# A change to a kernel

A Trainium2 kernel in Tile. Each change is traced through the code before it is run; then its result is given, and at the end why.

## The inputs

From the reference program:

~~~python
D_MODEL = 1024
BATCH = 1
SEQ = 1024
DEPTH = 1
GRID_W = 64
CTX_LEN = 256
HG_DK = 128
HG_WIDTH = D_MODEL // 2
HG_HEADS = HG_WIDTH // HG_DK
HG_CHUNK = 64
SC_WIDTH = D_MODEL // 4
SC_TAPS = 3
SG_WIDTH = D_MODEL // 4
SG_HEADS = 4
SG_HEAD_DIM = SG_WIDTH // SG_HEADS
SG_CHUNK = 128
MIX_WIDTH = HG_WIDTH + SC_WIDTH + SG_WIDTH
HG_STATE_COLS = 3 * HG_WIDTH
IN_COLS = 5 * HG_WIDTH + 3 * SC_WIDTH + 2 * SG_WIDTH
D_FF = 2816
N_MOD = 6
ALPHA = (2 * DEPTH) ** 0.25
BETA = (8 * DEPTH) ** -0.25
EPS = 1e-6
TINY = 1e-30
O_Q = 3 * HG_WIDTH
O_G = 4 * HG_WIDTH
O_SC = 5 * HG_WIDTH
O_SG = O_SC + 3 * SC_WIDTH
kernel_name = 'hybrid_hgrn2_shortconv_chunkmlp_dit'
F32 = jnp.float32
_first_inputs = setup_inputs
_narrow_inputs = setup_inputs
~~~

The reference program's inputs, by name, type and shape:

~~~text
x: float32 [1, 1024, 1024]
c: float32 [1, 1024]
ctx: float32 [1, 256, 1024]
c_ctx: float32 [1024]
ada_w: float32 [1, 1024, 6144]
ada_b: float32 [1, 6144]
w_in: float32 [1, 1024, 3840]
hg_lb: float32 [1, 2, 512]
hg_norm_g: float32 [1, 128]
sc_conv_w: float32 [1, 3, 256]
sg_ln_g: float32 [1, 256]
sg_ln_b: float32 [1, 256]
sg_w: float32 [1, 4, 128, 128]
sg_b: float32 [1, 4, 128]
w_out: float32 [1, 1024, 1024]
ln1_g: float32 [1, 1024]
ln1_b: float32 [1, 1024]
ffn_up: float32 [1, 1024, 5632]
ffn_conv_w: float32 [1, 3, 3, 2816]
ffn_conv_b: float32 [1, 2816]
ffn_down: float32 [1, 2816, 1024]
ln2_g: float32 [1, 1024]
ln2_b: float32 [1, 1024]
~~~

## The kernel

This version passes the check below. Parts that the changes do not touch are left out, as marked.

~~~python
from contextlib import ExitStack
import concourse.bass as bass
import concourse.tile as tile
from concourse import mybir
from concourse.masks import make_identity
F32 = mybir.dt.float32
F32R = mybir.dt.float32r
I32 = mybir.dt.int32
U8 = mybir.dt.uint8
AF = mybir.ActivationFunctionType
ALU = mybir.AluOpType
PSUM = bass.MemoryType.PSUM
DRAM = bass.MemoryType.DRAM
P = 128
T = 1024
D = 1024
TC = 256
KT = 8
NT = 8
DFF = 2816
FT = 22
H = 4
ALPHA = 2.0 ** 0.25
# ... lines 24 to 26 left out
ROWS, COLS = 16, 64
C_ADAB = 0
C_LB = 48
C_NG = 56
C_SCW = 57
C_CW = 63
C_CB = 63 + 9 * FT
C_N = C_CB + FT
# ... lines 35 to 40 stand in the diff
    def name(self, s):
        self.n += 1
        return f"{s}{self.n}"
    def S(self, shape=(1024,), dt=F32, nm="s"):
        return self.sp.tile([P, *shape], dt, tag="S", name=self.name(nm))
    def Wt(self, shape=(1024,), dt=F32R, nm="w"):
        return self.wp.tile([P, *shape], dt, tag="W", bufs=6, name=self.name(nm))
    def Rt(self, shape=(512,), nm="r"):
        return self.wp.tile([P, *shape], F32, tag="R", bufs=self.NR, name=self.name(nm))
    def bank(self, tag="A", shape=(512,)):
        return self.pp.tile([P, *shape], F32, tag=tag, bufs=4, name=self.name("ps" + tag))
    def small(self, shape, dt=F32, nm="sm", bufs=4):
        return self.cp.tile([P, *shape], dt, tag=nm, bufs=bufs, name=self.name(nm))
    def split(self, src, hi, lo):
        nc = self.nc
        nc.scalar.copy(hi, src)
        nc.vector.tensor_tensor(out=lo, in0=src, in1=hi.bitcast(F32), op=ALU.subtract)
    def load_unit(self, src, shape):
        hi, lo = self.Wt(shape, nm="wh"), self.Wt(shape, nm="wl")
        n = shape[0] // 2
        for i in range(2):
            c = slice(i * n, (i + 1) * n)
# ... lines 63 to 69 stand in the diff
    def mm3(self, out, lh, ll, rh, rl, first, last):
        mm = self.nc.tensor.matmul
        mm(out, lh, rh, start=first, stop=False)
        mm(out, lh, rl, start=False, stop=False)
        mm(out, ll, rh, start=False, stop=last)
    def rsqrt(self, y, v, n):
        nc = self.nc
        t = self.small([n], nm="nwt")
        yi = y.bitcast(I32)
        nc.vector.tensor_scalar(out=yi, in0=v.bitcast(I32), scalar1=1, scalar2=None, op0=ALU.logical_shift_right)
        nc.vector.tensor_scalar(out=yi, in0=yi, scalar1=-1, scalar2=0x5F3759DF, op0=ALU.mult, op1=ALU.add)
        for _ in range(3):
            nc.vector.tensor_tensor(out=t, in0=v, in1=y, op=ALU.mult)
            nc.vector.scalar_tensor_tensor(out=t, in0=t, scalar=-0.5, in1=y, op0=ALU.mult, op1=ALU.mult)
            nc.vector.scalar_tensor_tensor(out=y, in0=t, scalar=1.5, in1=y, op0=ALU.add, op1=ALU.mult)
    def ln_stats(self, tiles, tag):
        nc = self.nc
        n = len(tiles)
        mv = self.small([n, 2], nm=f"mv{tag}", bufs=2)
        for j, x in enumerate(tiles):
            st = self.small([2, 6], nm="bnst")
            for c in range(2):
                nc.vector.bn_stats(out=st[:, c, :], in_=x[:, c * 512:(c + 1) * 512])
            nc.vector.bn_aggr(out=mv[:, j, :], in_=st)
        ve = self.small([n], nm=f"ve{tag}", bufs=2)
        rs = self.small([n], nm=f"rs{tag}", bufs=2)
# ... lines 96 to 98 left out
    def normalise(self, dst, x, mv, rs, j):
        self.nc.vector.tensor_scalar(out=dst, in0=x, scalar1=mv[:, j, 0:1], scalar2=rs[:, j:j + 1],
                                     op0=ALU.subtract, op1=ALU.mult)
    def ada_col(self, j, sc, dst, tiles):
        nc = self.nc
        acc = self.small([2], nm="adaacc")
        n = D // len(tiles)
        for i, t in enumerate(tiles):
            nc.vector.tensor_tensor_reduce(out=t, in0=t, in1=sc[:, i * n:(i + 1) * n], scale=1.0,
                                           scalar=0.0 if i == 0 else acc[:, 0:1],
                                           op0=ALU.mult, op1=ALU.add, accum_out=acc[:, i:i + 1])
        acc = acc[:, len(tiles) - 1:len(tiles)]
        if (j // 8) in (1, 4):
            nc.vector.tensor_scalar(out=dst, in0=acc, scalar1=self.par[:, C_ADAB + j:C_ADAB + j + 1],
                                    scalar2=1.0, op0=ALU.add, op1=ALU.add)
        else:
            nc.vector.tensor_tensor(out=dst, in0=acc, in1=self.par[:, C_ADAB + j:C_ADAB + j + 1], op=ALU.add)
    def ada_load(self, j):
        ts = []
        for i in range(2):
            t = self.Rt()
            self.nc.sync.dma_start(t, self.a["ada"][j][:, i * 512:(i + 1) * 512])
            ts.append(t)
        return ts
    def build(self):
        tc, nc, a = self.tc, self.nc, self.a
        self.NR = 4
        with ExitStack() as ctx:
            self.cp = ctx.enter_context(tc.tile_pool(name="const", bufs=1))
            self.wp = ctx.enter_context(tc.tile_pool(name="wts", bufs=1))
            self.pp = ctx.enter_context(tc.tile_pool(name="psum", bufs=4, space=PSUM))
            self.dp = ctx.enter_context(tc.tile_pool(name="dram", bufs=1, space=DRAM))
            self.xnew = [self.dp.tile([P, D], F32, name=f"xnew{t}") for t in range(NT)]
            right = dict(side="right", reuse_waits="tile")
# ... lines 133 to 174 stand in the diff
        make_identity(nc, self.ident)
        self.ones = cp.tile([P, P], F32, name="ones")
        nc.gpsimd.memset(self.ones, 1.0)
        self.par = cp.tile([P, C_N], F32, name="par")
        nc.sync.dma_start(self.par, a["par"])
        self.mods = cp.tile([P, 48], F32, name="mods")
        self.cmods = cp.tile([P, 16], F32, name="cmods")
        self.s0 = cp.tile([P, H, 2, P], F32, name="s0")
        self.masks = cp.tile([P, 7, P], U8, name="masks")
        tmp = pool.tile([P, 4, P], I32, name="masktmp")
        ii, x, y = tmp[:, 0, :], tmp[:, 1, :], tmp[:, 2, :]
# ... lines 186 to 192 left out
        lb = self.par[:, C_LB:C_LB + 8]
        e = self.small([8], nm="lbe", bufs=1)
        r = self.small([8], nm="lbr", bufs=1)
        mx = self.small([8], nm="lbm", bufs=1)
        nc.vector.tensor_copy(mx, lb)
        nc.vector.tensor_tensor(out=e, in0=lb, in1=mx, op=ALU.subtract)
        nc.scalar.activation(e, e, AF.Exp)
        nc.vector.reciprocal(r, e)
        nc.vector.tensor_tensor(out=e, in0=e, in1=r, op=ALU.mult)
        self.lb = cp.tile([P, 8], F32, name="lb")
# ... lines 203 to 257 stand in the diff
            s = slice(g * 512, (g + 1) * 512)
            for kt in range(KT):
                self.mm3(banks[g], hi[:, kt, :], lo[:, kt, :], self.xh[kt][:, s], self.xl[kt][:, s], kt == 0, kt == KT - 1)
    def unit(self, ct):
        return self.load_unit(self.a["win"][ct], (KT, P))
    def proj(self, ct, tag="A"):
        u = self.unit(ct)
        b = [self.bank(tag) for _ in range(2)]
        self.proj_fm(u, b)
        return b
    def unit_tm(self, src):
        return [self.load_unit(src[i], (4, 256)) for i in range(2)]
    def proj_tm(self, src, xh, xl, ntt, evac):
        u = self.unit_tm(src)
        for t in range(ntt):
            if t % 2 == 0:
                b = self.bank("A", (2, 256))
            for kt in range(KT):
                hi, lo = u[kt // 4]
                lh, ll = xh(kt, t), xl(kt, t)
                self.mm3(b[:, t % 2, :], lh, ll, hi[:, kt % 4, :], lo[:, kt % 4, :],
                         kt == 0 and t % 2 == 0, kt == KT - 1 and t % 2 == 1)
            if t % 2 == 1:
                evac(t // 2, b)
# ... lines 282 to 319 stand in the diff
        self.proj_tm(self.a["wi"][i], xh, xl, NT,
                     lambda t2, b: self.nc.scalar.copy(vt[:, 2 * t2:2 * t2 + 2, :], b))
        return vt
    def scan_prep(self, s, h, zf, zb, zq):
        nc = self.nc
# ... lines 325 to 347 stand in the diff
        kq, F, Q, KD = s["kq"], s["F"], s["Q"], s["KD"]
        PT = s["PT"].rearrange("p (c t) -> p c t", t=P)
        for g in range(2):
            b = self.bank("B", (4, P))
            for c in range(4):
                t = slice((g * 4 + c) * P, (g * 4 + c + 1) * P)
                nc.tensor.matmul(b[:, c, :], KD[:, t], Q[:, t], start=c == 0, stop=c == 3)
            nc.scalar.copy(PT[:, g * 4:g * 4 + 4, :], b)
        for l in range(7):
            B = 1 << l
            n = T // (2 * B)
            A = self.S(nm="A")
            nc.scalar.copy(A.rearrange("p (n h b) -> p n h b", h=2, b=B),
                           strided(kq, 0, [[2 * B, n], [T + B, 2], [1, B]]))
            for g in range(2):
                b = self.bank("B", (4, P))
                for c in range(4):
                    t0 = (g * 4 + c) * P
                    nc.tensor.matmul(b[:, c, :], A[:, t0:t0 + P],
                                     strided(kq, 3 * T + t0, [[2 * B, P // (2 * B)], [B - T, 2], [1, B]]),
                                     start=c == 0, stop=c == 3)
                m = self.masks[:, l, :].rearrange("p (o t) -> p o t", o=1).broadcast_to([P, 4, P])
                nc.vector.copy_predicated(PT[:, g * 4:g * 4 + 4, :], m, b)
            fwd = strided(kq, 0, [[2 * T + B, 2], [2 * B, n], [1, B]])
            nc.vector.tensor_tensor(out=fwd, in0=fwd, in1=strided(F[0], B, [[-B, 2], [2 * B, n], [0, B]]), op=ALU.mult)
            bwd = strided(kq, T + B, [[2 * T - B, 2], [2 * B, n], [1, B]])
# ... lines 374 to 377 left out
    def scan_states(self, s, h, vt):
        nc = self.nc
        kq, F, PT = s["kq"], s["F"], s["PT"].rearrange("p (c t) -> p c t", t=P)
        hv = slice((h % 2) * P, (h % 2 + 1) * P)
        st = []
        for d in range(2):
# ... lines 384 to 397 left out
            order = range(NT) if d == 0 else range(NT - 1, -1, -1)
# ... lines 399 to 407 left out
        O = self.S((NT, P), nm="O")
        OSQ = self.S((NT, P), nm="OSQ")
        for g in range(2):
# ... lines 411 to 418 left out
            nc.scalar.activation(OSQ[:, g * 4:g * 4 + 4, :], O[:, g * 4:g * 4 + 4, :], AF.Square)
        b = self.bank("B", (8,))
        for c in range(NT):
            nc.tensor.matmul(b[:, c:c + 1], OSQ[:, c, :], self.ones[:, 0:1], start=c == 0, stop=c == NT - 1)
        ms, r = self.small([8], nm="rms", bufs=2), self.small([8], nm="rmr", bufs=2)
        nc.vector.tensor_scalar(out=ms, in0=b, scalar1=1.0 / P, scalar2=EPS, op0=ALU.mult, op1=ALU.add)
        self.rsqrt(r, ms, 8)
        b = self.pp.tile([8, P], F32, tag="B", bufs=4, name=self.name("rT"))
        nc.tensor.transpose(b, r, self.ident)
        rT = self.small([P], nm="diag", bufs=1)[0:8]
        nc.vector.tensor_copy(rT, b)
        for g in range(2):
            b = self.bank("B", (4, P))
            for c in range(4):
                k = g * 4 + c
                nc.tensor.matmul(b[:, c, :], self.ident[0:8, k:k + 1].broadcast_to([8, P]), rT, start=c == 0, stop=c == 3)
            o = O[:, g * 4:g * 4 + 4, :]
            nc.vector.tensor_tensor(out=o, in0=o, in1=b, op=ALU.mult)
        return O.rearrange("p c t -> p (c t)")
    def gate_head(self, O, h):
        nc = self.nc
        z = self.proj(16 + h)
        G = self.S(nm="G")
        for g in range(2):
            c = slice(g * 512, (g + 1) * 512)
# ... lines 444 to 453 stand in the diff
        xt = []
        for t in range(2):
            x = self.S(nm="ctx")
            nc.sync.dma_start(x, a["ctx"][t * P:(t + 1) * P])
            xt.append(x)
# ... lines 459 to 477 stand in the diff
                         lambda kt, t: cl[kt // 4][:, kt % 4, t * P:(t + 1) * P], 2,
                         lambda t2, b, i=i: nc.scalar.copy(vc[:, :, i * 256:(i + 1) * 256], b))
        for h in range(H):
            fk = self.S((2, 2, TC), nm="cfk")
            b = self.bank("A", (2, TC))
            for d in range(2):
                hi, lo = self.unit((1 + d) * 4 + h)
                for kt in range(KT):
                    self.mm3(b[:, d, :], hi[:, kt, :], lo[:, kt, :], ch[kt // 4][:, kt % 4, :], cl[kt // 4][:, kt % 4, :],
                             kt == 0 and d == 0, kt == KT - 1 and d == 1)
            nc.scalar.activation(fk[:, 0], b, AF.Sigmoid)
            nc.scalar.activation(fk[:, 1], b, AF.Sigmoid, scale=-1.0)
            dk = self.S((2, 512), nm="dk")
            dec = dk[:, 0, :].rearrange("p (d t) -> p d t", t=TC)
            for d in range(2):
                lb, oml = self.lb[:, d * 4 + h:d * 4 + h + 1], self.oml[:, d * 4 + h:d * 4 + h + 1]
# ... lines 494 to 500 stand in the diff
                    o = strided(dk, n - 1, [[-1, n]])
                    i0 = strided(fk, n, [[-1, n]])
                else:
                    nc.vector.memset(dec[:, 1, 0:1], 1.0)
                    o = strided(dk, TC + 1, [[1, n]])
                    i0 = strided(fk, TC, [[1, n]])
                nc.vector.tensor_tensor_scan(o, i0, i0, 1.0, ALU.mult, ALU.bypass)
                nc.vector.tensor_tensor(out=k, in0=k, in1=dec[:, d, :], op=ALU.mult)
            tp = self.bank("B", (4, P))
            for d in range(2):
                for j in range(2):
                    nc.tensor.transpose(tp[:, d * 2 + j, :], fk[:, 1, d, j * P:(j + 1) * P], self.ident)
            kt_ = dk[:, 1, :].rearrange("p (j k) -> p j k", k=P)
            nc.scalar.copy(kt_, tp)
            sp = self.bank("B", (2, P))
# ... lines 516 to 519 left out
            nc.scalar.copy(self.s0[:, h], sp)
    def short_conv(self):
        nc = self.nc
        res = []
        for f in range(2):
            y, cc, o = self.S(nm="scy"), self.S(nm="scc"), self.S(nm="sco")
            zc, zh = self.proj(22 + f), self.proj(24 + f)
            for g in range(2):
                s = slice(g * 512, (g + 1) * 512)
                nc.scalar.copy(cc[:, s], zc[g])
                nc.vector.tensor_tensor(out=y[:, s], in0=cc[:, s], in1=zh[g], op=ALU.mult)
            w = [self.par[:, C_SCW + f * 3 + i:C_SCW + f * 3 + i + 1] for i in range(3)]
            nc.scalar.activation(o, y, AF.Identity, scale=w[1])
            nc.vector.scalar_tensor_tensor(out=o[:, 1:T], in0=y[:, 0:T - 1], scalar=w[0], in1=o[:, 1:T], op0=ALU.mult, op1=ALU.add)
            nc.vector.scalar_tensor_tensor(out=o[:, 0:T - 1], in0=y[:, 1:T], scalar=w[2], in1=o[:, 0:T - 1], op0=ALU.mult, op1=ALU.add)
            zb = self.proj(20 + f)
            for g in range(2):
                s = slice(g * 512, (g + 1) * 512)
                nc.vector.tensor_tensor(out=o[:, s], in0=o[:, s], in1=zb[g], op=ALU.mult)
            res.append(o)
        return res
    def spatial_gate(self):
        nc, a = self.nc, self.a
        rows = self.S((2, 512), nm="sgrow")
# ... lines 544 to 551 left out
        xh, xl = self.x_tm()
        self.proj_tm(a["wv"], xh, xl, NT, lambda t2, b: nc.scalar.copy(VS[t2 // 2][:, (t2 % 2) * 2:(t2 % 2) * 2 + 2, :], b))
        sq = self.S((4, 256), nm="sgsq")
        for i in range(2):
            v = VS[i].rearrange("p t (h c) -> p (t h) c", c=64)
            q = sq.rearrange("p t (h c) -> p (t h) c", c=64)
            m, ve, rs = (self.small([16], nm=f"sg{x}", bufs=1) for x in "mvr")
            nc.vector.tensor_reduce(out=m, in_=v, axis=mybir.AxisListType.X, op=ALU.add)
            nc.vector.tensor_scalar(out=m, in0=m, scalar1=1.0 / 64, scalar2=None, op0=ALU.mult)
            bc = lambda x: x.rearrange("p (n o) -> p n o", o=1).broadcast_to([P, 16, 64])
            nc.vector.tensor_tensor(out=v, in0=v, in1=bc(m), op=ALU.subtract)
            nc.scalar.activation(q, v, AF.Square)
            nc.vector.tensor_reduce(out=ve, in_=q, axis=mybir.AxisListType.X, op=ALU.add)
            nc.vector.tensor_scalar(out=ve, in0=ve, scalar1=1.0 / 64, scalar2=EPS, op0=ALU.mult, op1=ALU.add)
            self.rsqrt(rs, ve, 16)
            nc.vector.tensor_tensor(out=v, in0=v, in1=bc(rs), op=ALU.mult)
            for j, op in ((0, ALU.mult), (1, ALU.add)):
                r = rows[:, j:j + 1, 0:256].broadcast_to([P, 4, 256])
                nc.vector.tensor_tensor(out=VS[i], in0=VS[i], in1=r, op=op)
        res = []
        for p in range(2):
            zu = self.proj(26 + p)
            o = self.S((NT, P), nm="sgo")
            for g in range(2):
                b = self.bank("B", (4, P))
                for c in range(4):
                    for hh in range(2):
                        hd = p * 2 + hh
                        nc.tensor.matmul(b[hh * 64:(hh + 1) * 64, c, :], VS[g][:, c, hd * 64:(hd + 1) * 64], wsb[:, hd, :],
                                         start=c == 0, stop=c == 3)
                og = o[:, g * 4:g * 4 + 4, :]
                nc.vector.tensor_tensor(out=og, in0=b, in1=wsb[:, 4 + p:5 + p, :].broadcast_to([P, 4, P]), op=ALU.add)
                nc.vector.tensor_tensor(out=og, in0=og, in1=zu[g].rearrange("p (c t) -> p c t", t=P), op=ALU.mult)
            res.append(o.rearrange("p c t -> p (c t)"))
        return res
    def gate_row(self, m):
        nc = self.nc
        row = self.Wt((D,), F32, nm="gate")
        for g in range(2):
            b = self.bank("B", (4, P))
            for j in range(4):
                k = g * 4 + j
                dg = self.small([P], nm="diag", bufs=1)
                nc.vector.tensor_scalar(out=dg, in0=self.ident, scalar1=self.mods[:, m * 8 + k:m * 8 + k + 1], scalar2=None, op0=ALU.mult)
                nc.tensor.matmul(b[:, j, :], self.ones, dg, start=j == 0, stop=j == 3)
            nc.scalar.copy(row[:, g * 512:(g + 1) * 512], b.rearrange("p c t -> p (c t)"))
        return row
    def row(self, name):
# ... lines 600 to 629 stand in the diff
                self.split(self.mix[kt][:, t * P:(t + 1) * P], mh[:, kt, :], ml[:, kt, :])
            banks = [self.bank("A") for _ in range(2)]
            for c in range(2):
# ... lines 633 to 648 stand in the diff
            for j in range(4):
                kt = q * 4 + j
                nc.tensor.transpose(tp[:, j, :], xn[:, kt * P:(kt + 1) * P], self.ident)
            for j in range(4):
                kt = q * 4 + j
                nc.scalar.activation(xn[:, kt * P:(kt + 1) * P], tp[:, j, :], AF.Identity,
                                     scale=self.mods[:, 32 + kt:33 + kt], bias=self.mods[:, 24 + kt:25 + kt])
            for j2 in range(2):
                k2 = q * 2 + j2
                v = xn[:, k2 * 256:(k2 + 1) * 256].rearrange("p (k t) -> p k t", t=P)
                self.split(v, self.x2[k2][0][g][:, :, c], self.x2[k2][1][g][:, :, c])
    def ffn_up(self, up):
        nc, a = self.nc, self.a
        for f in range(FT):
            h = self.h[f]
            asb = up.tile([P, T], F32, tag="a", bufs=2, name=self.name("a"))
            za = self.proj2(a["wup"][f], "A")
            cw = lambda i, j: self.par[:, C_CW + f * 9 + i * 3 + j:C_CW + f * 9 + i * 3 + j + 1]
            for g in range(2):
                s = slice(g * 512, (g + 1) * 512)
                nc.scalar.activation(h[:, s], za[g], AF.Identity, scale=cw(1, 1), bias=self.par[:, C_CB + f:C_CB + f + 1])
                nc.scalar.copy(asb[:, s], za[g])
            a3, h3 = (x.rearrange("p (r c) -> p r c", c=COLS) for x in (asb, h))
            for i in range(3):
                for j in range(3):
# ... lines 674 to 679 left out
                    nc.vector.scalar_tensor_tensor(out=o, in0=a3[:, r0 + di:r1 + di, c0 + dj:c1 + dj], scalar=cw(i, j), in1=o,
                                                   op0=ALU.mult, op1=ALU.add)
            nc.scalar.activation(h, h, AF.Gelu)
            zg = self.proj2(a["wup"][FT + f], "B")
            for g in range(2):
                s = slice(g * 512, (g + 1) * 512)
                nc.vector.tensor_tensor(out=h[:, s], in0=h[:, s], in1=zg[g], op=ALU.mult)
    def proj2(self, src, tag):
        hi, lo = self.load_unit(src, (KT, P))
        banks = [self.bank(tag) for _ in range(2)]
        for g in range(2):
            for kt in range(KT):
                xh, xl = (self.x2[kt // 2][p][g][:, kt % 2, :] for p in range(2))
                self.mm3(banks[g], hi[:, kt, :], lo[:, kt, :], xh, xl, kt == 0, kt == KT - 1)
# ... lines 694 to 701 stand in the diff
            def work(t, f, hh, wh, wl):
                s = slice(t * P, (t + 1) * P)
                for c in range(2):
# ... lines 705 to 731 stand in the diff
    c = np.ascontiguousarray
    w = x["w_in"][0]
    fm = w.reshape(KT, P, 30, P).transpose(2, 1, 0, 3)
    tm = lambda m: c(m.reshape(2, 4, P, -1, 256).transpose(3, 0, 2, 1, 4))
    up = x["ffn_up"][0].reshape(KT, P, 2 * FT, P).transpose(2, 1, 0, 3)
    w0 = np.stack([w[:, o:o + P].reshape(KT, P, P) for o in (512, 1024, 1536)], axis=2).reshape(KT, P, 384)
    col = lambda v: v.reshape(-1, P).T
    cw = x["ffn_conv_w"][0].reshape(9, FT, P).transpose(2, 1, 0).reshape(P, 9 * FT)
# ... lines 740 to 742 left out
    r = dict(
        x=x["x"][0], c=x["c"].reshape(1, D), ctx=x["ctx"][0], c_ctx=x["c_ctx"].reshape(1, D),
        ada=x["ada_w"][0].T.reshape(48, P, D), par=par, win=fm, w0=w0, wi=tm(w[:, 0:512]), wv=tm(w[:, 3584:3840])[0],
        sg_w=x["sg_w"][0].transpose(2, 0, 1), sg_b=x["sg_b"][0], sg_ln_g=x["sg_ln_g"].reshape(1, 256),
        sg_ln_b=x["sg_ln_b"].reshape(1, 256), w_out=x["w_out"][0], wup=up, w_down=x["ffn_down"][0],
        ln1_g=x["ln1_g"].reshape(1, D), ln1_b=x["ln1_b"].reshape(1, D),
        ln2_g=x["ln2_g"].reshape(1, D), ln2_b=x["ln2_b"].reshape(1, D))
# ... lines 750 to 764 left out
~~~

## The check

Each version is built for the chip and then run in the instruction-level simulator with its race detector on. The run must end, and the outputs must be finite and agree with the reference within bounds. A version can fail by a data race, a semaphore race, a deadlock, NaN or inf, wrong values, a read of memory that it has not written, or a refusal by the build. The simulator fills memory that was never written with NaN and refuses most reads of bytes that still belong to an earlier tile. Tile gives a tile its slot at its first write; tiles of one tag take their slots in the order in which the code first writes them, while other ready work may be reordered; a deadlock over slots is found when the kernel is built.

## Change 1, to the kernel above

~~~diff
--- before.py
+++ after.py
@@ -35,6 +35,7 @@
 def strided(t, off, dims):
     return bass.AP(t.tensor, t.offset + off, [list(t.ap[0])] + [list(d) for d in dims])
 class Builder:
+    AHEAD = 1200
     def __init__(self, tc, a, out):
         self.tc, self.nc, self.a, self.out = tc, tc.nc, a, out
         self.n = 0
@@ -63,7 +64,7 @@
             self.load_split(src[:, c], hi[:, c], lo[:, c], (n, shape[1]))
         return hi, lo
     def load_split(self, src, hi, lo, shape=(512,)):
-        with self.tc.high_priority():
+        with self.tc.high_priority(self.AHEAD):
             raw = self.Rt(shape)
             self.nc.sync.dma_start(raw, src)
             self.split(raw, hi, lo)
@@ -133,42 +134,41 @@
             left = dict(side="left", reuse_waits="tile")
             with tc.tile_pool(name="tmp", bufs=1, **left) as pool:
                 self.consts(pool)
+            self.kp = ctx.enter_context(tc.tile_pool(name="scan", bufs=1, **left))
             with ExitStack() as mid:
                 self.sp = mid.enter_context(tc.tile_pool(name="s", bufs=15, **right))
                 with tc.tile_pool(name="xm", bufs=1, **left) as xp:
                     self.xh = [xp.tile([P, T], F32R, name=f"xh{k}") for k in range(KT)]
                     self.xl = [xp.tile([P, T], F32R, name=f"xl{k}") for k in range(KT)]
-                    with tc.tile_pool(name="start", bufs=1, **left) as st:
-                        z0 = self.startup(st)
-                    with tc.tile_pool(name="scan", bufs=1, **left) as kp:
-                        self.kp = kp
-                        self.mixers(z0)
-                self.x2p = tc.tile_pool(name="xm2a", bufs=1, **left)
-                x2p = self.x2p.__enter__()
-                self.x2 = [[[None] * 2 for _ in range(2)] for _ in range(4)]
-                for k2 in range(4):
-                    for p in range(2):
-                        self.x2[k2][p][0] = x2p.tile([P, 2, 512], F32R, name=f"x2_{k2}{p}0")
+                    self.mixers(self.startup())
+                x2p = tc.tile_pool(name="xm2a", bufs=1, **left)
+                self.alloc_x2(x2p.__enter__(), 0)
                 with tc.tile_pool(name="wout", bufs=1, **left) as op:
                     self.out_proj(op)
             x2q = tc.tile_pool(name="xm2b", bufs=1, **left)
-            x2p2 = x2q.__enter__()
-            for k2 in range(4):
-                for p in range(2):
-                    self.x2[k2][p][1] = x2p2.tile([P, 2, 512], F32R, name=f"x2_{k2}{p}1")
+            self.alloc_x2(x2q.__enter__(), 1)
             with tc.tile_pool(name="ln1b", bufs=1, **left) as lp:
                 for t in range(4, 8):
-                    xn = lp.tile([P, D], F32, tag="xn", bufs=2, name=self.name("xn"))
+                    xn = lp.tile([P, D], F32, tag="xn", bufs=3, name=self.name("xn"))
                     nc.sync.dma_start(xn, self.xnew[t])
                     self.modulate2(lp, xn, t)
             with tc.tile_pool(name="h", bufs=1, **right) as hp:
-                self.h = [hp.tile([P, T], F32, name=f"h{f}") for f in range(FT)]
+                hk = [self.kp.tile([P, 4, T], F32, tag="kq", bufs=2, name=f"hk{i}") for i in range(2)]
+                hk.append(self.kp.tile([P, 2, T], F32, tag="vt", bufs=1, name="hk2"))
+                self.h = [hk[f // 4][:, f % 4, :] for f in range(10)]
+                self.h += [hp.tile([P, T], F32, name=f"h{f}") for f in range(10, FT)]
                 with tc.tile_pool(name="up", bufs=1, **left) as up:
                     self.ffn_up(up)
                 x2q.__exit__(None, None, None)
-                self.x2p.__exit__(None, None, None)
+                x2p.__exit__(None, None, None)
                 with tc.tile_pool(name="down", bufs=1, **left) as dn:
                     self.ffn_down(dn)
+    def alloc_x2(self, pool, g):
+        if g == 0:
+            self.x2 = [[[None] * 2 for _ in range(2)] for _ in range(4)]
+        for k2 in range(4):
+            for p in range(2):
+                self.x2[k2][p][g] = pool.tile([P, 2, 512], F32R, name=f"x2_{k2}{p}{g}")
     def consts(self, pool):
         nc, a, cp = self.nc, self.a, self.cp
         self.ident = cp.tile([P, P], F32, name="ident")
@@ -203,55 +203,70 @@
         self.oml = cp.tile([P, 8], F32, name="oml")
         nc.vector.tensor_tensor(out=self.lb, in0=e, in1=e, op=ALU.subtract)
         nc.vector.tensor_scalar(out=self.oml, in0=self.lb, scalar1=-1.0, scalar2=1.0, op0=ALU.mult, op1=ALU.add)
-    def startup(self, st):
+    def startup(self):
         nc, a, tc = self.nc, self.a, self.tc
-        xt = []
         self.sc = self.S(nm="silc")
         nc.sync.dma_start(self.sc, a["c"].broadcast_to([P, D]))
-        for t in range(NT):
-            x = self.S(nm="x")
-            nc.sync.dma_start(x, a["x"][t * P:(t + 1) * P])
-            xt.append(x)
-        sg = st.tile([P, D], F32, tag="v", bufs=2, name="sg")
+        xt = [self.S(nm="x") for _ in range(NT)]
+        for t in range(4):
+            nc.sync.dma_start(xt[t], a["x"][t * P:(t + 1) * P])
+        adat = self.kp.tile([P, 4, D], F32, tag="kq", bufs=2, name="adat")
+        misc = self.kp.tile([P, 4, T], F32, tag="kq", bufs=2, name="misc")
+        w0 = self.kp.tile([P, 4, 512], F32R, tag="vt", bufs=1, name="w0")
+        sg = misc[:, 0, :]
+        vs = [misc[:, 1, i * 512:(i + 1) * 512] for i in range(2)]
         nc.scalar.activation(sg, self.sc, AF.Sigmoid)
         nc.vector.tensor_tensor(out=self.sc, in0=self.sc, in1=sg, op=ALU.mult)
-        for g in range(2):
+        def norm(g):
             mv, rs = self.ln_stats(xt[4 * g:4 * g + 4], "x")
+            nm = self.small([4], nm="nmr", bufs=2)
+            nc.vector.scalar_tensor_tensor(out=nm, in0=mv[:, :, 0], scalar=-1.0, in1=rs, op0=ALU.mult, op1=ALU.mult)
             for j in range(4):
-                self.normalise(xt[4 * g + j], xt[4 * g + j], mv, rs, j)
-        acc = [[self.bank("A") for _ in range(2)], [self.bank("A") for _ in range(2)],
-               [self.bank("B") for _ in range(2)]]
+                x = xt[4 * g + j]
+                nc.scalar.activation(x, x, AF.Identity, scale=rs[:, j:j + 1], bias=nm[:, j:j + 1])
+        def load(kt):
+            ada = []
+            for m in range(2):
+                t = adat[:, (2 * kt + m) % 4, :]
+                nc.sync.dma_start(t, a["ada"][m * 8 + kt])
+                ada.append(t)
+            raw = misc[:, 2 + kt % 2, 0:384]
+            nc.sync.dma_start(raw, a["w0"][kt])
+            return ada, raw
+        def prep(ada, raw):
+            for m in range(2):
+                self.ada_col(m * 8 + kt, self.sc, self.mods[:, m * 8 + kt:m * 8 + kt + 1], [ada[m]])
+            wh, wl = (w0[:, kt % 2 * 2 + i, 0:384] for i in range(2))
+            self.split(raw, wh, wl)
+            return wh, wl
+        acc = [[self.bank("A"), None], [self.bank("A"), None], [self.bank("A"), None]]
+        def products(kt, g, wh, wl):
+            self.to_feature_major(vs[(2 * kt + g) % 2], xt, kt, self.mods[:, 8 + kt:9 + kt], self.mods[:, kt:kt + 1],
+                                  self.xh[kt], self.xl[kt], g)
+            s = slice(g * 512, (g + 1) * 512)
+            for i in range(3):
+                c = slice(i * P, (i + 1) * P)
+                self.mm3(acc[i][g], wh[:, c], wl[:, c], self.xh[kt][:, s], self.xl[kt][:, s], kt == 0, kt == KT - 1)
+        norm(0)
         for kt in range(KT):
-            for m in range(2):
-                t = st.tile([P, D], F32, tag="ada", bufs=4, name=self.name("ada"))
-                nc.sync.dma_start(t, a["ada"][m * 8 + kt])
-                self.ada_col(m * 8 + kt, self.sc, self.mods[:, m * 8 + kt:m * 8 + kt + 1], [t])
-            raw = st.tile([P, 384], F32, tag="wr", bufs=3, name=self.name("wr"))
-            nc.sync.dma_start(raw, a["w0"][kt])
-            wh = st.tile([P, 384], F32R, tag="wh", bufs=3, name=self.name("w0h"))
-            wl = st.tile([P, 384], F32R, tag="wl", bufs=3, name=self.name("w0l"))
-            self.split(raw, wh, wl)
-            self.to_feature_major(st, xt, kt, self.mods[:, 8 + kt:9 + kt], self.mods[:, kt:kt + 1],
-                                  self.xh[kt], self.xl[kt], T)
-            for g in range(2):
-                s = slice(g * 512, (g + 1) * 512)
-                for i in range(3):
-                    c = slice(i * P, (i + 1) * P)
-                    self.mm3(acc[i][g], wh[:, c], wl[:, c], self.xh[kt][:, s], self.xl[kt][:, s], kt == 0, kt == KT - 1)
+            ar = load(kt)
+            w = prep(*ar)
+            products(kt, 0, *w)
+            if kt == 0:
+                for t in range(4, 8):
+                    nc.sync.dma_start(xt[t], a["x"][t * P:(t + 1) * P])
+                norm(1)
+                acc[0][1], acc[1][1], acc[2][1] = self.bank("A"), self.bank("B"), self.bank("B")
+            products(kt, 1, *w)
         return acc
-    def to_feature_major(self, pool, xt, kt, scale, shift, hi, lo, n):
-        nc = self.nc
-        v = pool.tile([P, n], F32, tag="v", bufs=2, name=self.name("v"))
-        per = 512 // P
-        for g in range(0, n // P, per):
-            m = min(per, n // P - g)
-            tp = self.bank("B")
-            for j in range(m):
-                nc.tensor.transpose(tp[:, j * P:(j + 1) * P], xt[g + j][:, kt * P:(kt + 1) * P], self.ident)
-            s = slice(g * P, (g + m) * P)
-            nc.scalar.activation(v[:, s], tp[:, :m * P], AF.Identity, scale=scale, bias=shift)
-            nc.scalar.copy(hi[:, s], v[:, s])
-            nc.vector.tensor_tensor(out=lo[:, s], in0=v[:, s], in1=hi[:, s].bitcast(F32), op=ALU.subtract)
+    def to_feature_major(self, v, xt, kt, scale, shift, hi, lo, g):
+        nc = self.nc
+        tp = self.bank("B")
+        for j in range(4):
+            nc.tensor.transpose(tp[:, j * P:(j + 1) * P], xt[4 * g + j][:, kt * P:(kt + 1) * P], self.ident)
+        s = slice(g * 512, (g + 1) * 512)
+        nc.scalar.activation(v, tp, AF.Identity, scale=scale, bias=shift)
+        self.split(v, hi[:, s], lo[:, s])
     def proj_fm(self, unit, banks):
         hi, lo = unit
         for g in range(2):
@@ -282,38 +297,40 @@
     def x_tm(self):
         return (lambda kt, t: self.xh[kt][:, t * P:(t + 1) * P]), (lambda kt, t: self.xl[kt][:, t * P:(t + 1) * P])
     def mixers(self, z0):
-        nc = self.nc
         heads = [dict() for _ in range(H)]
         O = [None] * H
+        cx = self.ctx_prep()
         self.scan_prep(heads[0], 0, *z0)
         self.scan_levels(heads[0])
         vt = self.v_pair(0)
-        z1 = [self.proj(4 + 1), self.proj(8 + 1), self.proj(12 + 1, "B")]
-        self.scan_prep(heads[1], 1, *z1)
+        self.scan_prep(heads[1], 1, *self.z_head(1))
         self.scan_levels(heads[1])
-        self.ctx_states()
+        self.ctx_states(*cx)
         O[0] = self.scan_states(heads[0], 0, vt)
         O[1] = self.scan_states(heads[1], 1, vt)
-        z2 = [self.proj(4 + 2), self.proj(8 + 2), self.proj(12 + 2, "B")]
-        self.scan_prep(heads[2], 2, *z2)
+        self.scan_prep(heads[2], 2, *self.z_head(2))
         self.scan_levels(heads[2])
         vt = self.v_pair(1)
         O[2] = self.scan_states(heads[2], 2, vt)
-        z3 = [self.proj(4 + 3), self.proj(8 + 3), self.proj(12 + 3, "B")]
-        self.scan_prep(heads[3], 3, *z3)
+        self.scan_prep(heads[3], 3, *self.z_head(3))
         self.scan_levels(heads[3])
+        for h in range(2):
+            self.gate_head(O[h], h)
+        self.more_mods(16, 28)
+        sc = self.short_conv()
         O[3] = self.scan_states(heads[3], 3, vt)
-        self.more_mods()
-        sc = self.short_conv()
+        self.gate_head(O[2], 2)
+        self.more_mods(28, 40)
         sg = self.spatial_gate()
-        for h in range(H):
-            self.gate_head(O[h], h)
+        self.gate_head(O[3], 3)
         self.mix = O + sc + sg
-    def more_mods(self):
-        nc = self.nc
-        for j in range(16, 48):
-            with self.tc.high_priority():
-                self.ada_col(j, self.sc, self.mods[:, j:j + 1], self.ada_load(j))
+    def z_head(self, h):
+        return [self.proj(4 + h), self.proj(8 + h), self.proj(12 + h)]
+    def more_mods(self, j0, j1):
+        for j in range(j0, j1):
+            t = self.S(nm="ada")
+            self.nc.sync.dma_start(t, self.a["ada"][j])
+            self.ada_col(j, self.sc, self.mods[:, j:j + 1], [t])
     def v_pair(self, i):
         vt = self.kp.tile([P, NT, 256], F32, tag="vt", bufs=1, name=self.name("vt"))
         xh, xl = self.x_tm()
@@ -325,23 +342,23 @@
         kq = self.kp.tile([P, 4, T], F32, tag="kq", bufs=2, name=self.name("kq"))
         F = [self.S(nm="F") for _ in range(2)]
         Q, KD, PT = self.S(nm="Q"), self.S(nm="KD"), self.S(nm="PT")
+        oml = [self.oml[:, d * 4 + h:d * 4 + h + 1] for d in range(2)]
         for d, z in enumerate((zf, zb)):
-            lb, oml = self.lb[:, d * 4 + h:d * 4 + h + 1], self.oml[:, d * 4 + h:d * 4 + h + 1]
             for g in range(2):
                 c = slice(g * 512, (g + 1) * 512)
                 nc.scalar.activation(F[d][:, c], z[g], AF.Sigmoid)
                 nc.scalar.activation(kq[:, d, c], z[g], AF.Sigmoid, scale=-1.0)
-            nc.vector.tensor_scalar(out=F[d], in0=F[d], scalar1=oml, scalar2=lb, op0=ALU.mult, op1=ALU.add)
+            nc.scalar.activation(F[d], F[d], AF.Identity, scale=oml[d], bias=self.lb[:, d * 4 + h:d * 4 + h + 1])
             nc.vector.tensor_scalar(out=F[d], in0=F[d], scalar1=TINY, scalar2=None, op0=ALU.max)
-            nc.vector.tensor_scalar(out=kq[:, d, :], in0=kq[:, d, :], scalar1=oml, scalar2=None, op0=ALU.mult)
         for g in range(2):
             c = slice(g * 512, (g + 1) * 512)
             nc.scalar.activation(kq[:, 2, c], zq[g], AF.Sigmoid)
             nc.vector.scalar_tensor_tensor(out=Q[:, c], in0=zq[g], scalar=QSCALE, in1=kq[:, 2, c],
                                            op0=ALU.mult, op1=ALU.mult)
-        nc.vector.tensor_tensor(out=KD, in0=kq[:, 0, :], in1=kq[:, 1, :], op=ALU.add)
+        nc.scalar.activation(KD, kq[:, 1, :], AF.Identity, scale=oml[1])
+        nc.vector.scalar_tensor_tensor(out=KD, in0=kq[:, 0, :], scalar=oml[0], in1=KD, op0=ALU.mult, op1=ALU.add)
         for d in range(2):
-            nc.vector.tensor_tensor(out=kq[:, 2 + d, :], in0=Q, in1=F[d], op=ALU.mult)
+            nc.vector.scalar_tensor_tensor(out=kq[:, 2 + d, :], in0=Q, scalar=oml[d], in1=F[d], op0=ALU.mult, op1=ALU.mult)
         s.update(kq=kq, F=F, Q=Q, KD=KD, PT=PT)
     def scan_levels(self, s):
         nc = self.nc
@@ -444,10 +461,11 @@
             nc.scalar.activation(G[:, c], z[g], AF.Sigmoid)
             nc.vector.tensor_tensor(out=G[:, c], in0=z[g], in1=G[:, c], op=ALU.mult)
         nc.vector.scalar_tensor_tensor(out=O, in0=O, scalar=self.par[:, C_NG:C_NG + 1], in1=G, op0=ALU.mult, op1=ALU.mult)
-    def ctx_states(self):
+    def ctx_prep(self):
         nc, a = self.nc, self.a
         scc = self.S(nm="silcc")
-        sg = self.S(nm="sgc")
+        v = self.S((4, TC), nm="cv")
+        sg = v.rearrange("p k t -> p (k t)")
         nc.sync.dma_start(scc, a["c_ctx"].broadcast_to([P, D]))
         nc.scalar.activation(sg, scc, AF.Sigmoid)
         nc.vector.tensor_tensor(out=scc, in0=scc, in1=sg, op=ALU.mult)
@@ -459,19 +477,20 @@
         mv, rs = self.ln_stats(xt, "c")
         for j in range(2):
             self.normalise(xt[j], xt[j], mv, rs, j)
-        for j in range(16):
-            self.ada_col(j, scc, self.cmods[:, j:j + 1], self.ada_load(j))
         ch = [self.S((4, TC), F32R, nm="ch") for _ in range(2)]
         cl = [self.S((4, TC), F32R, nm="cl") for _ in range(2)]
-        v = self.S((4, TC), nm="cv")
         for kt in range(KT):
+            for j in (kt, 8 + kt):
+                self.ada_col(j, scc, self.cmods[:, j:j + 1], self.ada_load(j))
             tp = self.bank("B")
             for j in range(2):
                 nc.tensor.transpose(tp[:, j * P:(j + 1) * P], xt[j][:, kt * P:(kt + 1) * P], self.ident)
             vv = v[:, kt % 4, :]
             nc.scalar.activation(vv, tp[:, :TC], AF.Identity, scale=self.cmods[:, 8 + kt:9 + kt], bias=self.cmods[:, kt:kt + 1])
-            nc.scalar.copy(ch[kt // 4][:, kt % 4, :], vv)
-            nc.vector.tensor_tensor(out=cl[kt // 4][:, kt % 4, :], in0=vv, in1=ch[kt // 4][:, kt % 4, :].bitcast(F32), op=ALU.subtract)
+            self.split(vv, ch[kt // 4][:, kt % 4, :], cl[kt // 4][:, kt % 4, :])
+        return ch, cl
+    def ctx_states(self, ch, cl):
+        nc, a = self.nc, self.a
         vc = self.S((2, 512), nm="vc")
         for i in range(2):
             self.proj_tm(a["wi"][i], lambda kt, t: ch[kt // 4][:, kt % 4, t * P:(t + 1) * P],
@@ -494,7 +513,6 @@
                 f, k = fk[:, 0, d, :], fk[:, 1, d, :]
                 nc.vector.tensor_scalar(out=f, in0=f, scalar1=oml, scalar2=lb, op0=ALU.mult, op1=ALU.add)
                 nc.vector.tensor_scalar(out=f, in0=f, scalar1=TINY, scalar2=None, op0=ALU.max)
-                nc.vector.tensor_scalar(out=k, in0=k, scalar1=oml, scalar2=None, op0=ALU.mult)
                 n = TC - 1
                 if d == 0:
                     nc.vector.memset(dec[:, 0, n:TC], 1.0)
@@ -600,30 +618,32 @@
         r = self.Wt((D,), F32, nm="row")
         self.nc.sync.dma_start(r, self.a[name].broadcast_to([P, D]))
         return r
-    def residual_ln(self, y, x, banks, gate, lng, lnb, tmp):
-        nc = self.nc
-        for c in range(2):
-            s = slice(c * 512, (c + 1) * 512)
-            nc.vector.tensor_tensor(out=tmp[:, s], in0=banks[c], in1=gate[:, s], op=ALU.mult)
-        nc.vector.scalar_tensor_tensor(out=y, in0=x, scalar=ALPHA, in1=tmp, op0=ALU.mult, op1=ALU.add)
+    def ln_rows(self, y, lng, lnb):
+        nc = self.nc
         mv, rs = self.ln_stats([y], "t")
-        self.normalise(tmp, y, mv, rs, 0)
-        nc.vector.tensor_tensor(out=y, in0=tmp, in1=lng, op=ALU.mult)
-        nc.vector.tensor_tensor(out=y, in0=y, in1=lnb, op=ALU.add)
+        nc.vector.scalar_tensor_tensor(out=y, in0=y, scalar=mv[:, 0, 0:1], in1=lng, op0=ALU.subtract, op1=ALU.mult)
+        nc.vector.scalar_tensor_tensor(out=y, in0=y, scalar=rs[:, 0:1], in1=lnb, op0=ALU.mult, op1=ALU.add)
     def out_proj(self, op):
         nc, a = self.nc, self.a
         gate, lng, lnb = self.gate_row(2), self.row("ln1_g"), self.row("ln1_b")
-        wh, wl = [], []
-        for kt in range(KT):
-            h, l = op.tile([P, D], F32R, name=f"woh{kt}"), op.tile([P, D], F32R, name=f"wol{kt}")
+        order = [0, 1, 4, 5, 2, 6, 7, 3]
+        wh, wl = {}, {}
+        big = [self.kp.tile([P, 4, D], F32R, tag="kq", bufs=2, name=self.name("wok")) for _ in range(2)]
+        big.append(self.kp.tile([P, 2, D], F32R, tag="vt", bufs=1, name=self.name("wov")))
+        for i, kt in enumerate(order):
+            if i < 5:
+                wh[kt], wl[kt] = big[i // 2][:, 2 * (i % 2), :], big[i // 2][:, 2 * (i % 2) + 1, :]
+            else:
+                wh[kt], wl[kt] = op.tile([P, D], F32R, name=f"woh{kt}"), op.tile([P, D], F32R, name=f"wol{kt}")
             for c in range(2):
                 c = slice(c * 512, (c + 1) * 512)
-                self.load_split(a["w_out"][kt * P:(kt + 1) * P, c], h[:, c], l[:, c])
-            wh.append(h)
-            wl.append(l)
-        order = [4, 5, 6, 7, 0, 1, 2, 3]
+                with self.tc.high_priority(self.AHEAD):
+                    raw = self.Rt()
+                    nc.sync.dma_start(raw, a["w_out"][kt * P:(kt + 1) * P, c])
+                    nc.vector.tensor_tensor(out=raw, in0=raw, in1=gate[:, c], op=ALU.mult)
+                    self.split(raw, wh[kt][:, c], wl[kt][:, c])
         for t in range(NT):
-            x = op.tile([P, D], F32, tag="lx", bufs=1, name=self.name("lx"))
+            x = op.tile([P, D], F32, tag="lx", bufs=2, name=self.name("lx"))
             nc.sync.dma_start(x, a["x"][t * P:(t + 1) * P])
             mh, ml = self.S((KT, P), F32R, nm="mh"), self.S((KT, P), F32R, nm="ml")
             for kt in order:
@@ -633,16 +653,21 @@
                 s = slice(c * 512, (c + 1) * 512)
                 for kt in order:
                     self.mm3(banks[c], mh[:, kt, :], ml[:, kt, :], wh[kt][:, s], wl[kt][:, s], kt == order[0], kt == order[-1])
-            tmp, y = self.S(nm="lt"), self.S(nm="ly")
-            self.residual_ln(y, x, banks, gate, lng, lnb, tmp)
+            y = self.S(nm="ly")
+            for c in range(2):
+                s = slice(c * 512, (c + 1) * 512)
+                nc.vector.scalar_tensor_tensor(out=y[:, s], in0=x[:, s], scalar=ALPHA, in1=banks[c], op0=ALU.mult, op1=ALU.add)
+            self.ln_rows(y, lng, lnb)
             nc.sync.dma_start(self.xnew[t], y)
             if t < 4:
                 self.modulate2(None, y, t)
     def modulate2(self, pool, y, t):
         nc = self.nc
-        xn = self.S(nm="lz") if pool is None else pool.tile([P, D], F32, tag="lz", bufs=2, name=self.name("lz"))
+        xn = self.S(nm="lz") if pool is None else pool.tile([P, D], F32, tag="lz", bufs=3, name=self.name("lz"))
         mv, rs = self.ln_stats([y], "t")
-        self.normalise(xn, y, mv, rs, 0)
+        nm = self.small([1], nm="nmt", bufs=2)
+        nc.vector.scalar_tensor_tensor(out=nm, in0=mv[:, :, 0], scalar=-1.0, in1=rs, op0=ALU.mult, op1=ALU.mult)
+        nc.scalar.activation(xn, y, AF.Identity, scale=rs, bias=nm)
         g, c = t // 4, slice((t % 4) * P, (t % 4 + 1) * P)
         for q in range(2):
             tp = self.bank("B", (4, P))
@@ -694,8 +719,8 @@
         return banks
     def ffn_down(self, dn):
         nc, a = self.nc, self.a
-        gate, lng, lnb = self.gate_row(5), self.row("ln2_g"), self.row("ln2_b")
-        LAST = 3
+        LAST = 4
+        rows = None
         for g in range(2):
             banks = [[self.bank("A" if t < 2 else "B") for _ in range(2)] for t in range(4)]
             late = []
@@ -705,27 +730,43 @@
                     cs = slice(c * 512, (c + 1) * 512)
                     self.mm3(banks[t][c], hh[:, 0, s], hh[:, 1, s], wh[:, cs], wl[:, cs], f == 0, f == FT - 1)
             for f in range(FT):
-                wh = dn.tile([P, D], F32R, tag="dwh", bufs=4, name=self.name("dwh"))
-                wl = dn.tile([P, D], F32R, tag="dwl", bufs=4, name=self.name("dwl"))
+                if g == 0 and f < 3:
+                    wh, wl = self.Wt(nm="dwh"), self.Wt(nm="dwl")
+                else:
+                    wh = dn.tile([P, D], F32R, tag="dwh", bufs=5, name=self.name("dwh"))
+                    wl = dn.tile([P, D], F32R, tag="dwl", bufs=5, name=self.name("dwl"))
                 for c in range(2):
                     c = slice(c * 512, (c + 1) * 512)
                     self.load_split(a["w_down"][f * P:(f + 1) * P, c], wh[:, c], wl[:, c])
-                hh = dn.tile([P, 2, 512], F32R, tag="dh", bufs=4, name=self.name("dh"))
+                hh = dn.tile([P, 2, 512], F32R, tag="dh", bufs=5, name=self.name("dh"))
                 self.split(self.h[f][:, g * 512:(g + 1) * 512], hh[:, 0, :], hh[:, 1, :])
+                if g == 0 and f == 3:
+                    sc, sg = (dn.tile([P, D], F32, tag=i, bufs=2, name=self.name(i)) for i in ("fx", "fy"))
+                    nc.sync.dma_start(sc, a["c"].broadcast_to([P, D]))
+                    nc.scalar.activation(sg, sc, AF.Sigmoid)
+                    nc.vector.tensor_tensor(out=sc, in0=sc, in1=sg, op=ALU.mult)
+                if g == 0 and 3 <= f < 11:
+                    self.ada_col(37 + f, sc, self.mods[:, 37 + f:38 + f], self.ada_load(37 + f))
                 if f < FT - LAST:
                     for t in range(4):
                         work(t, f, hh, wh, wl)
                 else:
                     late.append((f, hh, wh, wl))
+            if rows is None:
+                rows = self.gate_row(5), self.row("ln2_g"), self.row("ln2_b")
+            gate, lng, lnb = rows
             for t in range(4):
                 for f, hh, wh, wl in late:
                     work(t, f, hh, wh, wl)
                 tt = g * 4 + t
                 x = dn.tile([P, D], F32, tag="fx", bufs=2, name=self.name("fx"))
                 nc.sync.dma_start(x, self.xnew[tt])
-                tmp = dn.tile([P, D], F32, tag="ft", bufs=2, name=self.name("ft"))
                 y = dn.tile([P, D], F32, tag="fy", bufs=2, name=self.name("fy"))
-                self.residual_ln(y, x, banks[t], gate, lng, lnb, tmp)
+                for c in range(2):
+                    s = slice(c * 512, (c + 1) * 512)
+                    nc.vector.tensor_tensor(out=y[:, s], in0=banks[t][c], in1=gate[:, s], op=ALU.mult)
+                    nc.vector.scalar_tensor_tensor(out=y[:, s], in0=x[:, s], scalar=ALPHA, in1=y[:, s], op0=ALU.mult, op1=ALU.add)
+                self.ln_rows(y, lng, lnb)
                 nc.sync.dma_start(self.out[tt * P:(tt + 1) * P], y)
 def layout(x):
     import numpy as np
~~~

### Trace

1. Hunks in order.
- `AHEAD = 1200`, passed to `high_priority` in `load_split`: priority only.
- `build`: pool `scan` (tags "kq" 2×16 KiB, "vt" 8 KiB) stays open to the end; `self.h[0..9]` become views of kq/vt tiles; `alloc_x2`; "xn" bufs 3.
- `startup`: x loads in two halves; ada, raw and v in kq tiles, w0 in a vt tile; PSUM accs 4 in "A", 2 in "B".
- `mixers`, `z_head`, `more_mods`: new order; third projection in tag "A"; ada tiles in tag "S"; columns 16..39 only.
- `scan_prep`: oml moved from kq[0..1] to KD and kq[2..3].
- `ctx_prep`/`ctx_states`: split; oml on k removed.
- `ln_rows`, `out_proj`: gate folded into w_out, weights in kq/vt, "lx" bufs 2.
- `modulate2`: normalisation on ScalarE, "lz" bufs 3.
- `ffn_down`: LAST 4, W tiles for f<3, dwh/dwl/dh bufs 5, columns 40..47 computed here, `gate_row(5)` moved behind the f loop, residual rewritten.

2. Space. The old mixers peak was scan 40 + S 60 + xm 64 = 164 KiB beside const and wts; the new one is the same set. `out_proj`: 40 + 60 + x2a 32 + wout 24 (three kt, two tiles, 4 KiB) + lx 8 = 164. `ffn_up`: 40 + h 48 + x2 64 + a 8 = 160. `ffn_down`: 40 + 48 + dwh 20 + dwl 20 + dh 20 + fx 8 + fy 8 = 164. No phase exceeds 164, so only the small const tags "nmr" ([4], bufs 2, 32 bytes of data) and "nmt" ([1], bufs 2, 8 bytes) are added to a total that fitted. Some const lines are left out, so the byte total cannot be formed.

3. Startup banks. Does anything need a ninth? First writes at kt=0: B for the transpose, then acc[i][0] in A, 3 slots. After `norm(1)`: acc[0][1] takes A slot 4, acc[1][1] and acc[2][1] take two of B. Two B slots remain for the transposes of kt=0 g=1 through kt=7, each freed by the activation into `v`. The `xt[4..7]` loads precede `products(0, 1)`, whose transposes are the first reads after `norm(1)`. For kt=7 adat slots are 14%4=2 and 15%4=3, raw is misc[3], wh/wl are w0[2..3]; reuse from kt=5 is ordered by tile dependencies. `prep` reads `kt` from the enclosing loop, which is current at the call. Nothing breaks here.

4. S slots. sc plus x is 9. `ctx_prep` adds scc, v, two ctx, ch, cl: 8, drawn from 6 free slots plus the x slots released once startup's transposes finish. After it sc, ch, cl (5) stay. Head 0: F, Q, KD, PT. With head 1: 5 + F, PT of head 0 (3) + 5 + A = 14. `ctx_states`: 5 + 3 + 3 + vc + fk + dk = 14. In `out_proj`: mix 8, mh, ml, y, lz = 12. All within 15 where the lines are printed; the state tiles of `scan_states` are left out.

5. `z_head` takes 6 A banks from 4 slots. Is that a cycle? The third projection waits for the release of zf's two banks. Their readers are `nc.scalar.activation(F[d][:, c], z[g], AF.Sigmoid)` and the one into kq[:, 0], which need only zf and free S and kq slots. Neither depends on zq, and work that is ready may go ahead. So the wait ends; only concurrency is lost.

6. oml algebra. kq[0..1] is now unscaled, and kq[2+d] = Q·oml[d]·F[d]. Level products pair kq[d] with kq[2+d], giving oml once. The diagonal uses KD = oml0·k0 + oml1·k1 with plain Q. States are built from unscaled k and s0 also loses its oml, so a query carrying oml supplies it. The state reading lines are left out, but the printed factors agree: one oml per path and direction, per partition.

7. `out_proj`. gate multiplies columns of w_out before the split, so ALPHA·x + bank matches the former ALPHA·x + bank·gate. `order` holds all of 0..7; i=0..4 fill big[0] (2), big[1] (2), big[2] (1) and the other three use op tiles. `gate_row(2)` reads mods 16..23, written by `more_mods(16, 28)`. It takes B banks when no accumulation occupies all four of them: `out_proj` accumulates in A. That closes, and it raises the same question for the other gate row.

8. `ffn_down`, g=0. `banks = [[self.bank("A" if t < 2 else "B") for _ in range(2)] for t in range(4)]`: t=0,1 take 2·2 = 4 A banks, t=2,3 take 4 B banks. `bank` has `bufs=4` per tag, so both tags are full once f=0 has run `work` for t=0..3 (f=0 < 22−4=18). First writes are at f=0, t=2 and t=3.
Trips: f=0..17 accumulate on all t; f=18..21 go to `late`. The sums are not read in that loop.

9. Then, with `rows is None`, comes `rows = self.gate_row(5), ...`. `gate_row` does `b = self.bank("B", (4, P))` for g=0 and 1, first written by `nc.tensor.matmul(b[:, j, :], self.ones, dg, ...)`. These are the fifth and sixth B tiles in code order. Could a B slot come free first? A slot returns only when all accessors of banks[2][0], [2][1], [3][0] or [3][1] have run. The last accessor of each is `nc.vector.tensor_tensor(out=y[:, s], in0=banks[t][c], in1=gate[:, s], op=ALU.mult)`.
That instruction reads `gate`, the row written by `nc.scalar.copy(row[:, g * 512:(g + 1) * 512], b...)`, a copy from the bank that has no slot. For c=0 it needs columns 0..511, from the first gate bank; that bank needs a B slot; every B slot is held by an instruction needing gate. The cycle is closed. In the old code `gate_row(5)` stood ahead of the f loop, where its B banks preceded the accumulators.

10. Can reordering escape? First writes within tag B follow code order, so the gate matmul cannot overtake f=0's writes to banks[2..3]. Freed A banks (t=0,1) do not help: the tag is fixed as "B", and t=0,1 need gate too. The cycle is independent of timing.

11. Remaining places. Columns 37+f for f=3..10 are 40..47, each written before the gate row reads them; fx and fy hold sc and sg until f=10. R tiles from `ada_load` need sc, which needs only a DMA and free fx slots. `h[0..9]`: f//4 gives 0, 1, 2 with indices to 1 in hk2, in bounds. The W tiles for f<3 use 6 slots and are released by `work`. `ln_rows`: (y−mean)·lng, then ·rstd + lnb, correct.

12. Weighing: the space, algebra and startup reuse close as far as printed. The B-bank cycle in `ffn_down` is certain on every schedule and is met when the slots are assigned at build. The forecast is a deadlock over PSUM slots of tag "B", between `gate_row(5)` and the first half's residual.

Verdict before the run: it deadlocks (chance of passing: 3 in 100).

### Result

The version deadlocked.

~~~text
DeadlockException: Deadlock detected!
Tile diag1292_9899 (needed by I-9900, InstTensorScalarPtr from kernel.py::613) is waiting for a slot of tag 'diag' of pool 'const' (bufs=1); all of that tag's slots are held by diag1291_9896.
Tile fx1316_10059 (needed by I-10060, InstDMACopy from kernel.py::763) is waiting for a slot of tag 'fx' of pool 'down' (bufs=2); all of that tag's slots are held by fx1302_9951, fx1309_10005.
Tile psB1290_9895 (needed by I-9898, InstMatmult from kernel.py::614) is waiting for a slot of tag 'B' of pool 'psum' (bufs=4); all of that tag's slots are held by psB1149_9103, psB1150_9104, psB1151_9105, psB1152_9106.
Tile psA1330_10143 (needed by I-10164, InstMatmult from kernel.py::73) is waiting for a slot of tag 'A' of pool 'psum' (bufs=4); all of that tag's slots are held by psA1145_9099, psA1146_9100, psA1147_9101, psA1148_9102.
Tile dh1367_10346 (needed by I-10347, InstTensorCopy from kernel.py::57) is waiting for a slot of tag 'dh' of pool 'down' (bufs=5); all of that tag's slots are held by dh1342_10161, dh1347_10198, dh1352_10235, dh1357_10272, dh1362_10309.
Tile dwh1363_10336 (needed by I-10340, InstTensorCopy from kernel.py::57) is waiting for a slot of tag 'dwh' of pool 'down' (bufs=5); all of that tag's slots are held by dwh1338_10151, dwh1343_10188, dwh1348_10225, dwh1353_10262, dwh1358_10299.
Tile r1375_10412 (needed by I-10413, InstDMACopy from kernel.py::69) is waiting for a slot of tag 'R' of pool 'wts' (bufs=4); all of that tag's slots are held by r1365_10338, r1366_10342, r1370_10375, r1371_10379.
If the tiles on a line above must be live at the same time, raise bufs= for their tag or give some of them another tag.
  line 802, in kernel: with tile.TileContext(nc) as tc:
~~~

## Trying a fix

Step 9 found it: `psB1290_9895` is `gate_row(5)`'s first bank, and `psB1149_9103` to `psB1152_9106` are `banks[2]` and `banks[3]`. A repair needs readers that free banks without `gate`. Two "fy" slots limit this to t=0,1, so the gate banks belong in "A".

~~~diff
--- before.py
+++ after.py
@@ -603,9 +603,9 @@
             res.append(o.rearrange("p c t -> p (c t)"))
         return res
-    def gate_row(self, m):
+    def gate_row(self, m, tag="B"):
         nc = self.nc
         row = self.Wt((D,), F32, nm="gate")
         for g in range(2):
-            b = self.bank("B", (4, P))
+            b = self.bank(tag, (4, P))
             for j in range(4):
                 k = g * 4 + j
@@ -754,5 +754,5 @@
                     late.append((f, hh, wh, wl))
             if rows is None:
-                rows = self.gate_row(5), self.row("ln2_g"), self.row("ln2_b")
+                rows = self.gate_row(5, "A"), self.row("ln2_g"), self.row("ln2_b")
             gate, lng, lnb = rows
             for t in range(4):
@@ -765,5 +765,6 @@
                 for c in range(2):
                     s = slice(c * 512, (c + 1) * 512)
-                    nc.vector.tensor_tensor(out=y[:, s], in0=banks[t][c], in1=gate[:, s], op=ALU.mult)
+                    nc.scalar.copy(y[:, s], banks[t][c])
+                    nc.vector.tensor_tensor(out=y[:, s], in0=y[:, s], in1=gate[:, s], op=ALU.mult)
                     nc.vector.scalar_tensor_tensor(out=y[:, s], in0=x[:, s], scalar=ALPHA, in1=y[:, s], op0=ALU.mult, op1=ALU.add)
                 self.ln_rows(y, lng, lnb)
~~~

The t=0 late products need no gate, and their two copies need one "fy" slot. They free two "A" banks for the gate row, whose first writes precede the second half's. Then t=0,1 finish and free "fy" for t=2,3. No tile is added and the product is unchanged. The risk is a fault that the deadlock hid, in values or in the second half, where "R", "dwh" and "dh" are all full; those wait only on work that now proceeds. Chance of passing: 86 in 100.

The patched version passed the check.

The run confirms that the cycle is gone and that no fault hidden behind it fails this check; the patched version was not run on a chip. The patch cures the fault and keeps the late gate row. It gives up a direct read of the sums: each half gains eight ScalarE copies, though t=0's two in the first half would suffice. The try's "A repair needs readers that free banks without `gate`" is too strict: `gate_row(5)` with columns 40..47 ahead of the f loop would also break the cycle. No hunk was tested alone.

## Why change 1 failed

A tile waits until a slot of its tag is released, and the message names that wait; the counts are in the code. The sums of t=2,3 could not release theirs, because their last reader also needed the row still to be made. Before the change, `gate_row(5)` stood ahead of the f loop, so its two banks took their slots first and could release them without waiting for the sums.

On a chip. The build stops while the instructions are being ordered, so no program exists and nothing reaches a chip.

The trace in hindsight. The forecast was right. Step 9 decided it, joining the fifth "B" tile to the residual's read of `gate`; the message names that wait.

Step 11 is false in "fx and fy hold sc and sg until f=10": sg is last read at f=3, by `out=sc, in0=sc, in1=sg`; only sc lasts to f=10. There too, "needs only a DMA and free fx slots" omits the fy slot for sg and the Sigmoid. Neither touches the finding.

Steps 4 and 6 lean on left-out state lines, and step 4 does not count `short_conv` or `spatial_gate`. The deadlock alone does not settle the algebra of step 6. The patched version keeps the code of steps 4, 5 and 6 unchanged, so its pass covers those doubts as far as the check reaches.

To carry over. When a helper that takes a slot is moved behind a loop whose tiles fill that tag, check whether the last reader of every such tile needs the helper's result, directly or through another slot that it waits for. If so, the slots can never come free.
